# Front section reordered: gated-value projection before the key projection, with x loaded and split in five pieces

A Trainium2 kernel in raw Bass, reviewed for correctness before it was run.

## The reference

~~~python
import jax, jax.numpy as jnp
from jax import lax
import numpy as np
D_MODEL = 1024
BATCH = 1
SEQ = 512
DEPTH = 1
MIX_WIDTH = D_MODEL
A_HEADS = 4
A_WIDTH = MIX_WIDTH // 2
A_HEAD_DIM = A_WIDTH // A_HEADS
CHUNK = 128
B_WIDTH = MIX_WIDTH - A_WIDTH
CONV_WIDTH = 3
IN_WIDTH = 2 * A_WIDTH + 3 * B_WIDTH
MEM_LEN = 256
X_HEADS = 4
X_HEAD_DIM = D_MODEL // X_HEADS
PEER_HEADS = 8
N_KEYS = 128
N_EXPERTS = N_KEYS * N_KEYS
PEER_TOPK = 16
D_KEY = 256
HALF_KEY = D_KEY // 2
PEER_BLOCK = 128
LN_EPS = 1e-5
DN_ALPHA = (2 * DEPTH) ** 0.25
DN_BETA = (8 * DEPTH) ** -0.25
kernel_name = "hybrid_sgu_shortconv_xattn_peer_deepnorm"
def _layernorm(x, g, b):
    xf = x.astype(jnp.float32)
    mu = jnp.mean(xf, axis=-1, keepdims=True)
    var = jnp.mean(jnp.square(xf - mu), axis=-1, keepdims=True)
    y = (xf - mu) * lax.rsqrt(var + LN_EPS) * g.astype(jnp.float32) + b.astype(jnp.float32)
    return y.astype(x.dtype)
def _gelu(x):
    return jax.nn.gelu(x, approximate=False)
def _hybrid_mixer(x, w_in, b_in, sgu_g, sgu_b, w_spatial, b_spatial, conv_w, w_out):
    bsz, seq, _ = x.shape
    z = jnp.einsum('bsd,de->bse', x, w_in) + b_in
    u_a, v_a, h_b, gate_b, gate_c = jnp.split(
        z, [A_WIDTH, 2 * A_WIDTH, 2 * A_WIDTH + B_WIDTH, 2 * A_WIDTH + 2 * B_WIDTH], axis=-1)
    u_a = _gelu(u_a)
    v_a = _gelu(v_a).reshape(bsz, seq // CHUNK, CHUNK, A_HEADS, A_HEAD_DIM)
    v_a = _layernorm(v_a, sgu_g, sgu_b)
    causal = jnp.tril(jnp.ones((CHUNK, CHUNK), dtype=bool))
    ws = jnp.where(causal[None], w_spatial, 0.0)
    mixed = jnp.einsum('hts,bcshd->bcthd', ws, v_a) + b_spatial.T[:, :, None]
    y_a = u_a * mixed.reshape(bsz, seq, A_WIDTH)
    zc = gate_c * h_b
    conv = lax.conv_general_dilated(
        zc, conv_w, window_strides=(1,), padding=((CONV_WIDTH - 1, 0),),
        dimension_numbers=('NWC', 'WIO', 'NWC'), feature_group_count=B_WIDTH)
    y_b = gate_b * conv
    y = jnp.concatenate([y_a, y_b], axis=-1)
    return jnp.einsum('bse,ed->bsd', y, w_out)
def _cross_attention(x, mem, w_q, w_kv, w_o):
    bsz, seq, _ = x.shape
    q = jnp.einsum('bsd,de->bse', x, w_q).reshape(bsz, seq, X_HEADS, X_HEAD_DIM)
    kv = jnp.einsum('bmd,de->bme', mem, w_kv).reshape(bsz, mem.shape[1], 2, X_HEADS, X_HEAD_DIM)
    k, v = kv[:, :, 0], kv[:, :, 1]
    scores = jnp.einsum('bshk,bmhk->bhsm', q, k).astype(jnp.float32) * (X_HEAD_DIM ** -0.5)
    p = jax.nn.softmax(scores, axis=-1).astype(x.dtype)
    o = jnp.einsum('bhsm,bmhk->bshk', p, v).reshape(bsz, seq, D_MODEL)
    return jnp.einsum('bsd,de->bse', o, w_o)
def _peer(x, w_query, sub_keys, w_down, w_up):
    bsz, seq, _ = x.shape
    n_tok = bsz * seq
    xt = x.reshape(n_tok, D_MODEL)
    q = jnp.einsum('td,de->te', xt, w_query).reshape(n_tok, PEER_HEADS, 2, HALF_KEY)
    sc = jnp.einsum('thpk,hpnk->thpn', q, sub_keys).astype(jnp.float32)
    va, ia = lax.top_k(sc[:, :, 0], PEER_TOPK)
    vb, ib = lax.top_k(sc[:, :, 1], PEER_TOPK)
    cand = (va[..., :, None] + vb[..., None, :]).reshape(n_tok, PEER_HEADS, PEER_TOPK * PEER_TOPK)
    top, flat = lax.top_k(cand, PEER_TOPK)
    expert = (jnp.take_along_axis(ia, flat // PEER_TOPK, axis=-1) * N_KEYS
              + jnp.take_along_axis(ib, flat % PEER_TOPK, axis=-1))
    gate = jax.nn.softmax(top, axis=-1).astype(x.dtype)
    n_blk = n_tok // PEER_BLOCK
    hk = PEER_HEADS * PEER_TOPK
    expert = expert.reshape(n_blk, PEER_BLOCK, hk)
    gate = gate.reshape(n_blk, PEER_BLOCK, hk)
    def block(args):
        xb, eb, gb = args
        act = _gelu(jnp.einsum('tkd,td->tk', w_down[eb], xb))
        return jnp.einsum('tk,tkd->td', gb * act, w_up[eb])
    out = lax.map(block, (xt.reshape(n_blk, PEER_BLOCK, D_MODEL), expert, gate))
    return out.reshape(bsz, seq, D_MODEL)
def _normal(k, shape, scale):
    return jax.random.normal(k, shape, jnp.float32) * scale
def setup_inputs(seed: int = 0) -> dict:
    key = jax.random.key(seed)
    ks = jax.random.split(key, 24)
    L, D = DEPTH, D_MODEL
    return {
        "x": _normal(ks[0], (BATCH, SEQ, D), 1.0),
        "mem": _normal(ks[1], (BATCH, MEM_LEN, D), 1.0),
        "w_in": _normal(ks[2], (L, D, IN_WIDTH), D ** -0.5),
        "b_in": _normal(ks[3], (L, IN_WIDTH), 0.02),
        "sgu_g": 1.0 + _normal(ks[4], (L, A_HEADS, A_HEAD_DIM), 0.02),
        "sgu_b": _normal(ks[5], (L, A_HEADS, A_HEAD_DIM), 0.02),
        "w_spatial": _normal(ks[6], (L, A_HEADS, CHUNK, CHUNK), CHUNK ** -0.5),
        "b_spatial": 1.0 + _normal(ks[7], (L, A_HEADS, CHUNK), 0.02),
        "conv_w": _normal(ks[8], (L, CONV_WIDTH, 1, B_WIDTH), CONV_WIDTH ** -0.5),
        "w_mix_out": _normal(ks[9], (L, MIX_WIDTH, D), MIX_WIDTH ** -0.5 * DN_BETA),
        "ln1_g": 1.0 + _normal(ks[10], (L, D), 0.02),
        "ln1_b": _normal(ks[11], (L, D), 0.02),
        "w_xq": _normal(ks[12], (L, D, D), D ** -0.5),
        "w_xkv": jnp.concatenate([_normal(ks[13], (L, D, D), D ** -0.5),
                                  _normal(ks[14], (L, D, D), D ** -0.5 * DN_BETA)], axis=-1),
        "w_xo": _normal(ks[15], (L, D, D), D ** -0.5 * DN_BETA),
        "ln2_g": 1.0 + _normal(ks[16], (L, D), 0.02),
        "ln2_b": _normal(ks[17], (L, D), 0.02),
        "w_pq": _normal(ks[18], (L, D, PEER_HEADS * D_KEY), D ** -0.5),
        "sub_keys": _normal(ks[19], (L, PEER_HEADS, 2, N_KEYS, HALF_KEY), HALF_KEY ** -0.5),
        "w_down": _normal(ks[20], (L, N_EXPERTS, D), D ** -0.5),
        "w_up": _normal(ks[21], (L, N_EXPERTS, D), DN_BETA),
        "ln3_g": 1.0 + _normal(ks[22], (L, D), 0.02),
        "ln3_b": _normal(ks[23], (L, D), 0.02),
    }
def reference(x, mem, w_in, b_in, sgu_g, sgu_b, w_spatial, b_spatial, conv_w, w_mix_out,
              ln1_g, ln1_b, w_xq, w_xkv, w_xo, ln2_g, ln2_b, w_pq, sub_keys, w_down, w_up,
              ln3_g, ln3_b):
    for l in range(DEPTH):
        h = _hybrid_mixer(x, w_in[l], b_in[l], sgu_g[l], sgu_b[l], w_spatial[l], b_spatial[l],
                          conv_w[l], w_mix_out[l])
        x = _layernorm(DN_ALPHA * x + h, ln1_g[l], ln1_b[l])
        h = _cross_attention(x, mem, w_xq[l], w_xkv[l], w_xo[l])
        x = _layernorm(DN_ALPHA * x + h, ln2_g[l], ln2_b[l])
        h = _peer(x, w_pq[l], sub_keys[l], w_down[l], w_up[l])
        x = _layernorm(DN_ALPHA * x + h, ln3_g[l], ln3_b[l])
    return x
_drawn_inputs = setup_inputs
def setup_inputs(seed=0):
    import zlib
    import numpy as np
    out = dict(_drawn_inputs(seed))
    spreads = {}
    factors = {'sgu_g': 3.437, 'sgu_b': 3.823, 'b_spatial': 3.081, 'ln3_g': 2.823, 'ln3_b': 2.91}
    for name, (base, spread) in spreads.items():
        noise = np.random.default_rng([zlib.crc32(name.encode()), seed]).standard_normal(out[name].shape)
        drawn = base * np.exp(spread * noise) if base else spread * noise
        out[name] = __import__('jax').numpy.asarray(drawn.astype(out[name].dtype))
    for name, factor in factors.items():
        out[name] = (out[name] * factor).astype(out[name].dtype)
    return out
~~~

## The kernel before

This version passed the check below.

Parts that the change does not touch are left out, as marked.

~~~python
import concourse.bass as bass
from concourse import mybir
from contextlib import ExitStack
from itertools import accumulate
F32 = mybir.dt.float32
F32R = mybir.dt.float32r
BF16 = mybir.dt.bfloat16
F16 = mybir.dt.float16
U32 = mybir.dt.uint32
ALU = mybir.AluOpType
ACT = mybir.ActivationFunctionType
AX = mybir.AxisListType
P = 128
D = 1024
S = 512
M = 256
KC = D // P
TB = S // P
MB = M // P
AH = 4
XH = 4
XD = D // XH
PH = 8
NK = 128
NS = 2 * PH
TOPK = 16
EPS = 1e-5
ALPHA = 2.0 ** 0.25
HALF = D // 2
NEG = -3.0e38
U_K, U_VA, U_CONV, U_UA, U_MIX, U_V, U_XQ, U_XO, FRONT_UNITS = 0, 8, 12, 24, 28, 36, 44, 52, 60
LN1_ORDER = (2, 3, 0, 1)
XQ_AGAIN = (4, 5, 6, 7, 0, 1, 2, 3)
RING = 4
WARM = 8
class Count:
    def __init__(self, sem):
        self.sem, self.n = sem, 0
    def up(self, ins):
        ins.then_inc(self.sem, 1)
# ... lines 41 to 45 left out
class Ring:
    def __init__(self, nc, ctx, name, t, units):
        self.nc, self.units, self.raw, self.w_hi, self.w_lo = nc, units, t["raw"], t["w_hi"], t["w_lo"]
        self.raw_full = [ctx.enter_context(nc.semaphore(f"{name}_raw_full{i}")) for i in range(RING)]
        self.hi_done = ctx.enter_context(nc.semaphore(f"{name}_hi_done"))
        self.split_done = ctx.enter_context(nc.semaphore(f"{name}_split_done"))
    def load_first(self, sp, s):
        sp.dma_start(self.raw[:, s, :], self.units[s]).then_inc(self.raw_full[s], 16)
    def high_first(self, act, s):
        act.wait_ge(self.raw_full[s], 16)
        self.nc.scalar.activation(self.w_hi[:, s, :], self.raw[:, s, :], ACT.Copy).then_inc(self.hi_done, 1)
    def low_first(self, pool, s):
        pool.wait_ge(self.hi_done, s + 1)
        self.nc.gpsimd.tensor_tensor(self.w_lo[:, s, :], self.raw[:, s, :], self.w_hi[:, s, :].bitcast(F32),
                                     ALU.subtract).then_inc(self.split_done, 1)
def front_parts(nc, sems, t, units, ring, next_ring):
    b_hi, b_lo, ps, ident = t["b_hi"], t["b_lo"], t["ps"], t["ident"]
    ctx = ExitStack()
    with ctx:
        def sb(name, shape, dt=F32):
            return ctx.enter_context(nc.sbuf_tensor(name, shape, dt))
        def sem(name):
            return sems.enter_context(nc.semaphore(name))
        raw, w_hi, w_lo, raw_full, hi_done, split_done = (
            ring.raw, ring.w_hi, ring.w_lo, ring.raw_full, ring.hi_done, ring.split_done)
        with ExitStack() as shared:
            xt_raw, kt, tok = (shared.enter_context(nc.sbuf_tensor(name, shape, F32)) for name, shape in (
# ... lines 73 to 114 left out
            return w_hi[:, u % RING, :], w_lo[:, u % RING, :]
        def pair_bank(b):
            return 2 * ((b + 2) % TB)
        def tokens(pair):
            return slice(pair * S // 2, (pair + 1) * S // 2)
        unit_done = sem("unit_done")
        mem_full = [sem(f"mem_full{i}") for i in range(KC // 2)]
        half_full, half_hi, half_split = sem("half_full"), sem("half_hi"), sem("half_split")
        zero_ready = sem("zero_ready")
        x_full = [sem(f"x_full{i}") for i in range(2)]
        xres_full, par_full, ln1_full, ln2_full = (
            sem("xres_full"), sem("par_full"), sem("ln1_full"), sem("ln2_full"))
        block_done, res_added = sem("block_done"), sem("res_added")
        mem_hi, mem_split, x_hi, x_split = sem("mem_hi"), sem("mem_split"), sem("x_hi"), sem("x_split")
        kt_done = sem("kt_done")
        vhi_done, v_done = sem("vhi_done"), sem("v_done")
        ws_ready = sem("ws_ready")
        va_in, va_gelu, va_ready = sem("va_in"), sem("va_gelu"), sem("va_ready")
        z_read, y_made, yhi_done, y_split = sem("z_read"), sem("y_made"), sem("yhi_done"), sem("y_split")
# ... lines 134 to 136 left out
        q_ready, sc_done, mx_ready, exp_done, p_ready = (
            sem("q_ready"), sem("sc_done"), sem("mx_ready"), sem("exp_done"), sem("p_ready"))
        p_tr, p_hi, p_split = sem("p_tr"), sem("p_hi"), sem("p_split")
        o_done, o_hi, o_split = sem("o_done"), sem("o_hi"), sem("o_split")
        x2_ready, x2_tr, x2_hi, x2_split = sem("x2_ready"), t["x2_tr"], sem("x2_hi"), t["x2_split"]
        xq_done, xo_free = sem("xq_done"), sem("xo_free")
        dve_step = sem("dve_step")
        passed_pool = sem("passed_pool")
        def front_sp(sp):
            sp.dma_start(raw[:, 0, 0:HALF], units[0][:, 0:HALF]).then_inc(half_full, 16)
            for i in range(KC // 2):
                sp.dma_start(kt[:, 2 * i:2 * i + 2, :], t["mem_t"][:, 2 * i:2 * i + 2, :]).then_inc(mem_full[i], 16)
                if i == 0:
                    sp.dma_start(raw[:, 0, HALF:], units[0][:, HALF:]).then_inc(raw_full[0], 16)
            def load_x(i):
                c = slice(i * KC // 2, (i + 1) * KC // 2)
                sp.dma_start(xt_raw[:, c, :], t["x_t"][:, c, :]).then_inc(x_full[i], 16)
            for u in range(1, 2 * RING):
                if u == RING:
                    load_x(0)
                if u == RING + 2:
                    load_x(1)
                if u >= RING:
                    sp.wait_ge(split_done, u + 1 - RING)
                sp.dma_start(raw[:, u % RING, :], units[u]).then_inc(raw_full[u % RING], 16)
            with sp.Fori(2, FRONT_UNITS // RING) as r:
                for s in range(RING):
                    sp.wait_ge(split_done, RING * r + (s + 1 - RING))
                    sp.dma_start(raw[:, s, :], units[bass.ds(RING * r + s, 1)].rearrange("o p n -> (o p) n")
                                 ).then_inc(raw_full[s], 16)
            sp.wait_ge(x1_ready, TB)
            sp.dma_start(lng[:], t["ln2_g"].partition_broadcast(P)).then_inc(ln2_full, 16)
            sp.dma_start(lnb[:], t["ln2_b"].partition_broadcast(P)).then_inc(ln2_full, 16)
            for s in range(RING):
                sp.wait_ge(split_done, FRONT_UNITS + (s + 1 - RING))
                next_ring.load_first(sp, s)
            def store(b):
# ... lines 174 to 177 left out
            for s in range(RING):
                sp.wait_ge(next_ring.split_done, s + 1)
                sp.dma_start(raw[:, s, :], next_ring.units[RING + s]).then_inc(next_ring.raw_full[s], 16)
            store(2)
            store(3)
        def front_pool(pool):
            def split_low(r, s):
                u = RING * r + s
                held(pool, hi_done, u + 1, passed_pool)
                nc.gpsimd.tensor_tensor(w_lo[:, s, :], raw[:, s, :], w_hi[:, s, :].bitcast(F32),
                                        ALU.subtract).then_inc(split_done, 1)
            pool.wait_ge(split_done, U_VA)
            with pool.Fori(U_VA // RING, U_CONV // RING) as r:
                for s in range(RING):
                    split_low(r, s)
            pool.wait_ge(par_full, 16 * 8)
            nc.gpsimd.affine_select(out=wst[:], in_=wst[:], pattern=[[0, AH], [1, P]], compare_op=ALU.is_ge,
                                    fill=0.0, base=0, channel_multiplier=-1).then_inc(ws_ready, 1)
            with pool.Fori(U_CONV // RING, U_XQ // RING + 1) as r:
                for s in range(RING):
                    split_low(r, s)
            for u in range(U_XQ + RING, FRONT_UNITS):
                pool.wait_ge(hi_done, u + 1)
                if u >= U_XO + RING + 2:
                    pool.wait_ge(p_tr, TB)
                hi, lo = parts(u)
                nc.gpsimd.tensor_tensor(lo, raw[:, u % RING, :], hi.bitcast(F32), ALU.subtract).then_inc(split_done, 1)
            for s in range(RING):
                pool.wait_ge(xo_free, s + 1)
                next_ring.low_first(pool, s)
        def front_act(act):
            highs = iter(range(FRONT_UNITS))
            def high_parts(until):
                for u in highs:
                    s = u % RING
                    act.wait_ge(raw_full[s], 16 * (u // RING) + 16)
                    if u >= U_XO + RING:
                        act.wait_ge(sc_done, TB)
                    elif u >= U_XO:
                        act.wait_ge(xq_done, KC + RING + u - U_XO + 1)
                    elif u >= U_XQ + RING:
                        act.wait_ge(unit_done, U_MIX + KC)
                    elif u >= RING:
                        act.wait_ge(unit_done, u - RING + 1)
                    nc.scalar.activation(parts(u)[0], raw[:, s, :], ACT.Copy).then_inc(hi_done, 1)
                    if u + 1 == until:
                        return
            act.wait_ge(half_full, 16)
            nc.scalar.activation(w_hi[:, 0, 0:HALF], raw[:, 0, 0:HALF], ACT.Copy).then_inc(half_hi, 1)
            act.wait_ge(mem_full[0], 16)
            nc.scalar.activation(mem_t_hi[:, 0:2, :], kt[:, 0:2, :], ACT.Copy).then_inc(mem_hi, 1)
            act.wait_ge(raw_full[0], 16)
            nc.scalar.activation(w_hi[:, 0, HALF:], raw[:, 0, HALF:], ACT.Copy).then_inc(hi_done, 1)
            next(highs)
            for i in range(1, KC // 2):
                c = slice(2 * i, 2 * i + 2)
                act.wait_ge(mem_full[i], 16)
                nc.scalar.activation(mem_t_hi[:, c, :], kt[:, c, :], ACT.Copy).then_inc(mem_hi, 1)
            def x_high(i):
                c = slice(i * KC // 2, (i + 1) * KC // 2)
                act.wait_ge(x_full[i], 16)
                nc.scalar.activation(a_hi[:, c, :], xt_raw[:, c, :], ACT.Copy).then_inc(x_hi, 1)
            high_parts(RING)
            x_high(0)
            high_parts(RING + 2)
            x_high(1)
            high_parts(U_VA)
            act.dma_start(bcol[:], t["bcol"]).then_inc(par_full, 16)
            act.dma_start(cw[:], t["cw"]).then_inc(par_full, 16)
            act.dma_start(wst[:], t["wst"]).then_inc(par_full, 16)
            act.dma_start(bias_va[:], t["bias_va"].partition_broadcast(P)).then_inc(par_full, 16)
            act.dma_start(sgu_g[:], t["sgu_g"].partition_broadcast(P)).then_inc(par_full, 16)
            act.dma_start(sgu_b[:], t["sgu_b"].partition_broadcast(P)).then_inc(par_full, 16)
            act.dma_start(bsp[:].rearrange("p h t -> p (h t)"), t["bsp"].partition_broadcast(P)).then_inc(par_full, 16)
            act.dma_start(ident[:], t["eye"]).then_inc(par_full, 16)
            high_parts(U_VA + RING)
            act.dma_start(xres[:], t["x_tok"]).then_inc(xres_full, 16)
            act.dma_start(lng[:], t["ln1_g"].partition_broadcast(P)).then_inc(ln1_full, 16)
            act.dma_start(lnb[:], t["ln1_b"].partition_broadcast(P)).then_inc(ln1_full, 16)
            high_parts(U_VA + 4 + RING)
            for b in range(TB):
                act.wait_ge(va_in, b + 1)
                nc.scalar.activation(tok[:, b, :], tok[:, b, :], ACT.Gelu).then_inc(va_gelu, 1)
            act.wait_ge(var_ready, 1)
            nc.scalar.activation(sd[:], vc[:], ACT.Sqrt).then_inc(sd_ready, 1)
            for j in range(4):
                high_parts(U_CONV + 3 * (j + 1) + RING)
                act.wait_ge(z_read, 3 * j + 3)
                nc.scalar.activation(b_hi[:, 4 + j, :], y_t[:, j % 2, :], ACT.Copy).then_inc(yhi_done, 1)
            for j in range(4):
                act.wait_ge(unit_done, U_UA + j + 1)
                nc.scalar.activation(u_t[:, j, :], ps[:, 4 + j, :], ACT.Gelu,
                                     bias=bcol[:, j:j + 1]).then_inc(u_ready, 1)
# ... lines 271 to 273 left out
            for j in range(4):
                act.wait_ge(y_made, j + 1)
                nc.scalar.activation(b_hi[:, j, :], y_t[:, j % 2, :], ACT.Copy).then_inc(yhi_done, 1)
            high_parts(U_MIX + KC + RING + 1)
            act.wait_ge(var_ready, 2)
            nc.scalar.activation(sd[:, 0:TB], vc[:, 0:TB], ACT.Sqrt).then_inc(sd_ready, 1)
            def x1_high(b):
                act.wait_ge(x1_tr, b + 1)
                nc.scalar.activation(a_hi[:, :, b * P:(b + 1) * P],
                                     ps[:, 2 * b:2 * b + 2, :].rearrange("p a (c j) -> p (a c) j", j=P),
                                     ACT.Copy).then_inc(x1_hi, 1)
            def query_out(n):
                e = n if n < KC else XQ_AGAIN[n - KC]
                act.wait_ge(xq_done, n + 1)
                nc.scalar.activation(q_t[:, e, tokens(n // KC)], ps[:, n % 4, 0:S // 2], ACT.Copy).then_inc(q_ready, 1)
            def exponents(b):
                act.wait_ge(mx_ready, b + 1)
# ... lines 291 to 297 left out
            def probs_high(b):
                act.wait_ge(p_tr, b + 1)
                nc.scalar.activation(b_hi[:, :, b * P:(b + 1) * P],
                                     ps[:, pair_bank(b):pair_bank(b) + 2, :].rearrange("p a (c j) -> p (a c) j", j=P),
                                     ACT.Copy).then_inc(p_hi, 1)
            def o_high(n):
                pair, e = divmod(n, KC)
# ... lines 305 to 310 left out
            def x2_high(b):
                act.wait_ge(x2_tr, b + 1)
                nc.scalar.activation(b_hi[:, :, b * P:(b + 1) * P],
                                     ps[:, pair_bank(b):pair_bank(b) + 2, :].rearrange("p a (c j) -> p (a c) j", j=P),
                                     ACT.Copy).then_inc(x2_hi, 1)
            def next_high(s):
                act.wait_ge(xo_free, s + 1)
# ... lines 318 to 321 left out
            high_parts(U_XQ + RING)
            act.wait_ge(unit_done, U_V + KC)
            for m in range(MB):
                nc.scalar.activation(v_hi[:, m, :], ps[:, 4 + 2 * m:6 + 2 * m, :], ACT.Copy).then_inc(vhi_done, 1)
            for e in range(KC):
                if e < RING:
# ... lines 328 to 366 left out
        def front_pe(pe):
# ... lines 368 to 403 left out
                    ready(i3)
                    part(i3, b0).then_inc(block_done, 1)
                    part(i1, b3).then_inc(unit_done, 1)
                    part(i2, b2)
                    part(i3, b1).then_inc(block_done, 1)
                    part(i2, b3).then_inc(unit_done, 1)
                    part(i3, b2).then_inc(block_done, 1)
                    part(i3, b3).then_inc(unit_done, 1)
            def by_channel(u, bank, x_hi_, x_lo_, tokens=S, halves=None):
                if u:
                    pe.wait_ge(split_done, u + 1)
                else:
                    pe.wait_ge(half_split, 1)
                s = u % RING
                for k in range(KC):
                    if u == 0 and k == KC // 2:
                        pe.wait_ge(split_done, 1)
                    if halves is not None and k % 2 == 0:
                        pe.wait_ge(halves, k // 2 + 1)
                    c = slice(k * P, (k + 1) * P)
                    last = mm3(ps[:, bank, 0:tokens], w_hi[:, s, c], w_lo[:, s, c], x_hi_[:, k, :], x_lo_[:, k, :],
                               k == 0, k == KC - 1)
                last.then_inc(unit_done, 1)
            pe.wait_ge(zero_ready, 1)
            for i in range(WARM):
                nc.tensor.matmul(ps[:, KC - 1, 0:S // 2], zc[:, 0:P], zc[:, 0:S // 2], start=True, stop=True)
            for e in range(KC):
                by_channel(U_K + e, e, mem_t_hi, mem_t_lo, M, halves=mem_split)
            pe.wait_ge(kt_done, 4)
            for u in range(4):
                if u % 2 == 0:
                    pe.wait_ge(x_split, u // 2 + 1)
                pe.wait_ge(split_done, U_VA + u + 1)
                s = (U_VA + u) % RING
                for i in range(2):
                    k = 2 * u + i
                    c = slice(i * HALF, (i + 1) * HALF)
                    for b in range(TB):
                        tk = slice(b * P, (b + 1) * P)
                        last = mm3(ps[:, b, :], a_hi[:, k, tk], a_lo[:, k, tk], w_hi[:, s, c], w_lo[:, s, c],
                                   k == 0, k == KC - 1)
                last.then_inc(unit_done, 1)
            pe.wait_ge(kt_done, KC)
            for u in range(12):
                if u == 4:
                    pe.wait_ge(va_in, TB)
                if u >= KC:
                    pe.wait_ge(z_read, u - KC + 1)
                by_channel(U_CONV + u, (4 + u) % KC, a_hi, a_lo)
            pe.wait_ge(ws_ready, 1)
            pe.wait_ge(z_read, KC)
            pe.wait_ge(va_ready, 1)
            for h in range(AH):
                for b in range(TB):
                    last = nc.tensor.matmul(ps[:, h, b * P:(b + 1) * P], tok[:, b, h * P:(h + 1) * P], wst[:, h, :],
# ... lines 459 to 473 left out
            def query_unit(n):
                e = n if n < KC else XQ_AGAIN[n - KC]
                pe.wait_ge(split_done, U_XQ + e + 1)
                if n >= 4:
                    pe.wait_ge(q_ready, n - 3)
# ... lines 479 to 551 left out
            for i in range(KC):
                pe.wait_ge(split_done, U_XO + i + 1)
                for b in range(2):
                    last = out_part(i, b)
# ... lines 556 to 581 left out
        def front_dve(dve):
# ... lines 583 to 652 left out
            nc.vector.memset(zc[:, 0:S // 2], 0.0).then_inc(zero_ready, 1)
            def mem_low(i):
                c = slice(2 * i, 2 * i + 2)
                dve.wait_ge(mem_hi, i + 1)
                low_part(mem_t_lo[:, c, :], mem_t_hi[:, c, :], kt[:, c, :], mem_split)
            def unit_low(u):
                dve.wait_ge(hi_done, u + 1)
                low_part(w_lo[:, u % RING, :], w_hi[:, u % RING, :], raw[:, u % RING, :], split_done)
            def x_low(i):
                c = slice(i * KC // 2, (i + 1) * KC // 2)
                dve.wait_ge(x_hi, i + 1)
                low_part(a_lo[:, c, :], a_hi[:, c, :], xt_raw[:, c, :], x_split)
            def key_out(e):
                dve.wait_ge(unit_done, U_K + e + 1)
                nc.vector.tensor_copy(kt[:, e, :], ps[:, e, 0:M]).then_inc(kt_done, 1)
            dve.wait_ge(half_hi, 1)
            low_part(w_lo[:, 0, 0:HALF], w_hi[:, 0, 0:HALF], raw[:, 0, 0:HALF], half_split)
            mem_low(0)
            dve.wait_ge(hi_done, 1)
            low_part(w_lo[:, 0, HALF:], w_hi[:, 0, HALF:], raw[:, 0, HALF:], split_done)
            for i in range(1, KC // 2):
                mem_low(i)
            for u in range(1, RING):
                unit_low(u)
            dve.wait_ge(mem_split, KC // 2)
            x_low(0)
            for e in range(RING):
                if e == 2:
                    x_low(1)
                unit_low(RING + e)
                key_out(e)
            for e in range(RING, KC):
                key_out(e)
            dve.wait_ge(par_full, 16 * 8)
            dve.wait_ge(unit_done, U_VA + 4)
            for b in range(TB):
                nc.vector.tensor_tensor(tok[:, b, :], ps[:, b, :], bias_va[:], ALU.add).then_inc(va_in, 1)
            for b in range(TB):
                dve.wait_ge(va_gelu, b + 1)
                for h in range(AH):
                    step.up(nc.vector.bn_stats(bst[:, AH * b + h, :], tok[:, b, h * P:(h + 1) * P]))
            done()
            for i in range(16):
                step.up(nc.vector.bn_aggr(mv[:, i, :], bst[:, i, :]))
            variance_wide()
            inv_std_wide()
            for b in range(TB):
                for h in range(AH):
                    i = AH * b + h
                    c = slice(h * P, (h + 1) * P)
                    step.up(nc.vector.tensor_scalar(tok[:, b, c], tok[:, b, c], mv[:, i, 0:1], rc[:, i:i + 1],
                                                    ALU.subtract, ALU.mult))
            done()
            step.up(nc.vector.tensor_tensor(tok[:], tok[:], sgu_g[:].unsqueeze(1).broadcast_to([P, TB, HALF]), ALU.mult))
            done()
            nc.vector.tensor_tensor(tok[:], tok[:], sgu_b[:].unsqueeze(1).broadcast_to([P, TB, HALF]),
                                    ALU.add).then_inc(va_ready, 1)
            step.up(nc.vector.memset(zc[:, 0:2], 0.0))
            dve.wait_ge(x_split, 2)
            def y_low(n):
                dve.wait_ge(yhi_done, n + 1)
                low_part(b_lo[:, (4 + n) % 8, :], b_hi[:, (4 + n) % 8, :], y_t[:, n % 2, :], y_split)
            for j in range(4):
                dve.wait_ge(unit_done, U_CONV + 3 * j + 1)
                if j:
                    dve.wait_ge(z_read, 3 * j)
                nc.vector.tensor_scalar(h_t, ps[:, (4 + 3 * j) % KC, :], bcol[:, 8 + j:9 + j], None,
                                        ALU.add).then_inc(z_read, 1)
                dve.wait_ge(z_read, 3 * j + 1)
                dve.wait_ge(unit_done, U_CONV + 3 * j + 2)
                nc.vector.scalar_tensor_tensor(out=zc[:, 2:], in0=ps[:, (5 + 3 * j) % KC, :],
                                               scalar=bcol[:, 16 + j:17 + j], in1=h_t,
# ... lines 725 to 733 left out
                if j >= 2:
                    dve.wait_ge(y_split, j - 1)
                dve.wait_ge(unit_done, U_CONV + 3 * j + 3)
                nc.vector.scalar_tensor_tensor(out=y_t[:, j % 2, :], in0=ps[:, (6 + 3 * j) % KC, :],
                                               scalar=bcol[:, 12 + j:13 + j], in1=c_t,
# ... lines 739 to 763 left out
            for i, b in enumerate(LN1_ORDER):
                if i < TB - 1:
                    dve.wait_ge(block_done, i + 1)
                else:
                    dve.wait_ge(unit_done, U_MIX + KC)
                ready = residual(b, 2 * b, b < 2)
                if i:
# ... lines 771 to 874 left out
PAIRS = 64
PAIR_ROWS = ((0, 1, 16, 0), (1, 4, 8, 16), (4, 8, 4, 40), (8, 16, 1, 56))
# ... lines 877 to 962 left out
def score_parts(nc, ctx, t, units, ring, next_ring, room):
    b_hi, b_lo, ps = t["b_hi"], t["b_lo"], t["ps"]
    def sem(name):
        return ctx.enter_context(nc.semaphore(name))
# ... lines 967 to 982 left out
    def scores_sp(sp):
# ... lines 984 to 986 left out
        with sp.Fori(2, rounds) as r:
            for s in range(RING):
                sp.wait_ge(split_done, RING * r + (s + 1 - RING))
                sp.dma_start(raw[:, s, :], units[bass.ds(RING * r + s, 1)].rearrange("o p n -> (o p) n")
                             ).then_inc(raw_full[s], 16)
        for s in range(RING):
            sp.wait_ge(split_done, NS + (s + 1 - RING))
            next_ring.load_first(sp, s)
        for s in range(RING):
            sp.wait_ge(next_ring.split_done, s + 1)
            sp.dma_start(raw[:, s, :], next_ring.units[RING + s]).then_inc(next_ring.raw_full[s], 16)
    def scores_pool(pool):
        def split_low(r, s):
            u = RING * r + s
# ... lines 1001 to 1006 left out
        for s in range(RING):
            pool.wait_ge(unit_done, NS + (s + 1 - RING))
            next_ring.low_first(pool, s)
    def scores_pe(pe):
# ... lines 1011 to 1052 left out
    def scores_act(act):
        def high_part(r, s):
            u = RING * r + s
            act.wait_ge(raw_full[s], 16 * r + 16)
            act.wait_ge(unit_done, u - (RING - 1))
            nc.scalar.activation(w_hi[:, s, :], raw[:, s, :], ACT.Copy).then_inc(hi_done, 1)
        def queries_out(r, s, first):
            u = RING * r + s
            act.wait_ge(unit_done, u + 1)
            if not first:
                act.wait_ge(ss_done, u - (RING - 1))
            nc.scalar.activation(qs[:, s, :], ps[:, 4 + s if first else s, :], ACT.Copy).then_inc(qs_ready, 1)
        for s in range(RING):
            high_part(1, s)
# ... lines 1067 to 1097 left out
DB = TB - 1
DT = DB * P
GB = TB - 1
HK = PH * TOPK
TILES = NK
RT = 8
RJ = 2
HT = RT // 2
GSCALE = 2.0 ** 15
W4 = RING
ACTS = 4
ROWS = 4
LEAD = 11
BLOCK_TILES = 32
CHOICE_TILES = 16
EXP_TILE = 6
TURN_TILE = 14
SPLIT_TILE = 120
ROUNDS = P // RT
HELD = TILES - ACTS
PIECES = 16
STORES = ((0, 1), (2, 3)) + tuple((i,) for i in range(4, PIECES))
HS = 5
GG = 4
KEPT = DB - 1
PB = NK // PIECES
XB = 6
XT = 16
T = DT - XT
XQ = P // XT
XM = HK // XQ
XS = P - XT
XROUNDS = XT // RT
NR = HK + XM
ASK_TILE, DOT_TILE, COEF_TILE = 90, 107, 113
X_ROUND_TILES = (116, 119)
PRODUCT_TILE = 121
BY_BLOCK = 3
ROW_EVERY = 16
GATHERED_NORM = 121
DOWN_BANKS = 2
GATE_BANK = 3
PICK_BANK = 5
# ... lines 1141 to 1148 left out
CHOICE_DOTS = 10
BLOCK_DOTS = tuple(range(1, 17)) + (16,) + tuple(i for i in range(17, 32) for _ in range(1 + (i % 2 == 0 or i == 31)))
X_FIRST = 2 * len(BLOCK_DOTS) + 22
# ... lines 1152 to 1162 left out
def program(nc, t, all_units, out, rings):
# ... lines 1164 to 1167 left out
    with ctx:
        front_sp, front_pool, front_act, front_pe, front_dve = front_parts(nc, ctx, t, all_units, front_ring, query_ring)
        def sb(name, shape, dt=F32):
            return ctx.enter_context(nc.sbuf_tensor(name, shape, dt))
        def sem(name):
            return ctx.enter_context(nc.semaphore(name))
# ... lines 1174 to 1259 left out
        def _(sp):
            front_sp(sp)
            scores_sp(sp)
            def load(u):
                sp.wait_ge(split_done, u - W4 + 1)
                src = t["down_t"][u] if u < TILES else t["up_t"][u - TILES]
                sp.dma_start(raw[:, u % W4, :], src).then_inc(raw_full[u % W4], 16)
            def load_act(j):
                if j >= HS:
# ... lines 1269 to 1327 left out
        @block.gpsimd
        def _(pool):
            front_pool(pool)
            scores_pool(pool)
            def split_low(u):
                s = u % W4
                pool.wait_ge(hi_done, u + 1)
                nc.gpsimd.tensor_tensor(w_lo[:, s, :], raw[:, s, :], w_hi[:, s, :].bitcast(F32),
                                        ALU.subtract).then_inc(split_done, 1)
            def gather(r):
                j = r % ROWS
                if r >= ROWS:
                    pool.wait_ge(row_free, r - ROWS + 1)
                x = extra_row(r)
                if x == 0:
                    pool.wait_ge(x_ids_full, 16)
                m = r - NR if r >= NR else gathered_row(r)
                ids = expert[:, m:m + 1] if x is None else x_expert[:, x:x + 1]
# ... lines 1346 to 1348 left out
            for u in range(TILES):
                if 0 < u < SPLIT_TILE:
                    split_low(u + W4 - 1)
                if u == LEAD:
                    pool.wait_ge(experts_ready, 1)
                for r in range(NR):
                    if min(gathers[r], TILES - 1) == u:
# ... lines 1356 to 1363 left out
        def _(act):
            front_act(act)
            scores_act(act)
            def high_part(u):
                act.wait_ge(raw_full[u % W4], 16 * (u // W4) + 16)
                act.wait_ge(tile_done, u - W4 + 1)
                nc.scalar.activation(w_hi[:, u % W4, :], raw[:, u % W4, :], ACT.Copy).then_inc(hi_done, 1)
            def gelu(u):
                act.wait_ge(tile_done, u + 1)
# ... lines 1373 to 1378 left out
            def gate_out(b, rho):
                for i in range(2):
                    act.wait_ge(half_done, halves * b + 2 * rho + i + 1)
                    c = slice(RT * rho + HT * i, RT * rho + HT * i + HT)
                    nc.scalar.activation(gmat[:, :, c].rearrange("p b j -> p j b"),
                                         ps[:, GATE_BANK + i, :].rearrange("p (j b) -> p j b", j=HT),
                                         ACT.Copy).then_inc(half_free, 1)
            def store_piece(b, i):
                if i == 0:
                    act.wait_ge(half_free, halves * (b + 1))
                act.dma_start(t["gate_d"][b, :, PB * i * P:(PB * i + PB) * P],
                              gmat[:, PB * i:PB * i + PB, :].rearrange("p b j -> p (b j)")).then_inc(gate_stored, 16)
            def h_high(j):
                act.wait_ge(h_ready, 2 * j + 2)
                if j >= 2:
                    act.wait_ge(tile_done, TILES + max(0, j - W4 + 1))
                nc.scalar.activation(h_slot(b_hi, j % W4), h_part(j), ACT.Copy).then_inc(h_hi_done, 1)
            for u in range(TILES):
                gelu(u)
                high_part(u + W4)
                b, i = divmod(u - LEAD, BLOCK_TILES)
                if u == W4 - 1:
                    act.wait_ge(xb_full, 16)
                    act.wait_ge(sc_ready, NS)
                    nc.scalar.activation(ident_h[:], ident[:], ACT.Copy).then_inc(ident_ready, 1)
                    nc.scalar.activation(xb.rearrange("p i (c j) -> p (i c) j", j=P), xb_in, ACT.Copy
                                         ).then_inc(xb_ready, 1)
# ... lines 1406 to 1438 left out
            def moments(i, x):
                junk = rows[:, i, :].rearrange("p (i c) -> p i c", i=2)
                nc.scalar.activation(junk, x, ACT.Copy, accum_out=total[:, i:i + 1]).then_inc(act_step, 1)
                act.wait_ge(act_step, 3 * i - 2)
                nc.scalar.activation(centre[:, i:i + 1], total[:, i:i + 1], ACT.Copy, scale=-1.0 / D
# ... lines 1444 to 1455 left out
        def _(pe):
            front_pe(pe)
            scores_pe(pe)
            def turn_picks(b):
                pe.wait_ge(ident_ready, 1)
                pe.wait_ge(picks_ready, b + 1)
                if b:
                    pe.wait_ge(half_free, halves * b)
                for i in range(4):
                    last = nc.tensor.transpose(cols[:, i, :], picks[:, i].rearrange("p h k -> p (h k)"), ident_h[:])
# ... lines 1466 to 1498 left out
            for u in range(W4, TILES):
# ... lines 1500 to 1508 left out
                if u in X_ROUND_TILES:
                    extra_round(X_ROUND_TILES.index(u))
            pe.wait_ge(half_free, halves * DB)
            def up_part(j, b):
                s = (TILES + j) % W4
# ... lines 1514 to 1537 left out
        def _(dve):
# ... lines 1539 to 1644 left out
            for b in range(DB):
                first = made[0]
                top_experts(nc, step, done, k, b, lambda: dots_until(made[0] + 1),
                            lambda: dve.wait_ge(half_done, halves * b) if b else None,
                            lambda: dve.wait_ge(half_free, halves * b) if b else None, picks)
                dve.wait_ge(exp_out, b + 2)
                gates(nc, step, done, k, gparts[:, 0], GSCALE)
# ... lines 1652 to 1681 left out
            for u in range(tail, TILES):
# ... lines 1683 to 1688 left out
                if u == PRODUCT_TILE:
                    dve.wait_ge(half_free, halves * DB)
                    for j in range(3):
                        product(j)
# ... lines 1693 to 1775 left out
def build(nc, ins, out):
    ctx = ExitStack()
    with ctx:
        def sb(name, shape, dt=F32):
            return ctx.enter_context(nc.sbuf_tensor(name, shape, dt))
        t = dict(ins)
        t["x2_d"] = nc.dram_tensor("x2_d", (TB, P, D), F32, kind="Internal").ap()
        t["act_d"] = nc.dram_tensor("act_d", (TILES, P, DT), F32, kind="Internal").ap()
        t["x_ids_d"] = nc.dram_tensor("x_ids_d", (XT, HK), U32, kind="Internal").ap()
        t["x_act_d"] = nc.dram_tensor("x_act_d", (XT, HK), F32, kind="Internal").ap()
        t["gate_d"] = nc.dram_tensor("gate_d", (KEPT, P, TILES * P), F32, kind="Internal").ap()
        t["ident"] = sb("ident", [P, P])
        t["expert"], t["gate"], t["dn"] = sb("expert", [P, HK], U32), sb("gate", [P, PH, TOPK]), sb("dn", [P, HK])
        t["ps"] = ctx.enter_context(nc.psum_tensor("ps", [P, 8, HALF], F32))
        t["raw"], t["w_hi"], t["w_lo"] = (sb("raw", [P, RING, D]), sb("w_hi", [P, RING, D], F32R),
                                          sb("w_lo", [P, RING, D], F32R))
        t["x2_stored"], t["down_done"] = (ctx.enter_context(nc.semaphore(name)) for name in ("x2_stored", "down_done"))
        t["gelu_done"] = ctx.enter_context(nc.semaphore("gelu3_done"))
        t["x2_tr"], t["x2_split"] = (ctx.enter_context(nc.semaphore(name)) for name in ("x2_tr", "x2_split"))
# ... lines 1795 to 1801 left out
def layout(x, mem, w_in, b_in, sgu_g, sgu_b, w_spatial, b_spatial, conv_w, w_mix_out, ln1_g, ln1_b, w_xq, w_xkv,
# ... lines 1803 to 1805 left out
    def by_rows(w):
        return w.reshape(-1, P, D)
    def by_columns(w):
        return w.reshape(KC, P, -1, P).transpose(2, 1, 0, 3).reshape(-1, P, D)
    w = w_in[0]
    a = D // 2
    va = w[:, a:2 * a].reshape(4, 2, P, a).transpose(0, 2, 1, 3).reshape(4, P, D)
    h, gb, gc = (by_columns(w[:, 2 * a + i * a:2 * a + (i + 1) * a]) for i in range(3))
    conv = np.stack([h, gc, gb], 1).reshape(12, P, D)
    mix = by_rows(w_mix_out[0])
    units = np.concatenate([by_columns(w_xkv[0][:, :D]), va, conv, by_columns(w[:, :a]), mix[KC // 2:], mix[:KC // 2],
                            by_rows(w_xkv[0][:, D:]), by_columns(w_xq[0]), by_rows(w_xo[0]), by_columns(w_pq[0])])
    return {
        "units": units,
        "mem_t": c(mem[0].T.reshape(KC, P, M).transpose(1, 0, 2)),
        "x_t": c(x[0].T.reshape(KC, P, S).transpose(1, 0, 2)),
        "x_tok": c(x[0].reshape(TB, P, D).transpose(1, 0, 2)),
        "bcol": c(b_in[0].reshape(20, P).T),
        "cw": c(conv_w[0][:, 0].reshape(3, 4, P).transpose(2, 0, 1)),
        "wst": c(w_spatial[0].transpose(2, 0, 1)),
# ... lines 1826 to 1835 left out
def kernel(**inputs):
# ... lines 1837 to 1841 left out
    ins = {k[3:]: nc.dram_tensor(k, v.shape, mybir.dt.from_np(v.dtype), kind="ExternalInput").ap()
           for k, v in arrays.items()}
    out = nc.dram_tensor("out", (1, S, D), F32, kind="ExternalOutput").ap()
# ... lines 1845 to 1848 left out
~~~

## The change

The front section now starts with the four value-half units of the gating branch, and the eight key units follow. The x tile arrives in five pieces interleaved with the first weight units, so TensorE can start on the first channel block once half a weight unit and one slice of x are split. Memory loads and parameter loads move behind that start. The key results go to banks 4 to 7 and then 0 to 3, so their evacuation and the bias add on the value half overlap with matmuls.

~~~diff
--- before.py
+++ after.py
@@ -27,9 +27,10 @@
 EPS = 1e-5
 ALPHA = 2.0 ** 0.25
 HALF = D // 2
 NEG = -3.0e38
-U_K, U_VA, U_CONV, U_UA, U_MIX, U_V, U_XQ, U_XO, FRONT_UNITS = 0, 8, 12, 24, 28, 36, 44, 52, 60
+U_VA, U_K, U_CONV, U_UA, U_MIX, U_V, U_XQ, U_XO, FRONT_UNITS = 0, 4, 12, 24, 28, 36, 44, 52, 60
+X_PIECES = (slice(0, 1), slice(1, 2), slice(2, 4), slice(4, 6), slice(6, 8))
 LN1_ORDER = (2, 3, 0, 1)
 XQ_AGAIN = (4, 5, 6, 7, 0, 1, 2, 3)
 RING = 4
 WARM = 8
@@ -120,9 +121,9 @@
         unit_done = sem("unit_done")
         mem_full = [sem(f"mem_full{i}") for i in range(KC // 2)]
         half_full, half_hi, half_split = sem("half_full"), sem("half_hi"), sem("half_split")
         zero_ready = sem("zero_ready")
-        x_full = [sem(f"x_full{i}") for i in range(2)]
+        x_full = [sem(f"x_full{i}") for i in range(len(X_PIECES))]
         xres_full, par_full, ln1_full, ln2_full = (
             sem("xres_full"), sem("par_full"), sem("ln1_full"), sem("ln2_full"))
         block_done, res_added = sem("block_done"), sem("res_added")
         mem_hi, mem_split, x_hi, x_split = sem("mem_hi"), sem("mem_split"), sem("x_hi"), sem("x_split")
@@ -142,23 +143,22 @@
         xq_done, xo_free = sem("xq_done"), sem("xo_free")
         dve_step = sem("dve_step")
         passed_pool = sem("passed_pool")
         def front_sp(sp):
+            def load_x(i):
+                c = X_PIECES[i]
+                sp.dma_start(xt_raw[:, c, :], t["x_t"][:, c, :]).then_inc(x_full[i], 16)
             sp.dma_start(raw[:, 0, 0:HALF], units[0][:, 0:HALF]).then_inc(half_full, 16)
+            load_x(0)
+            sp.dma_start(raw[:, 0, HALF:], units[0][:, HALF:]).then_inc(raw_full[0], 16)
+            load_x(1)
+            for u in range(1, RING):
+                sp.dma_start(raw[:, u, :], units[u]).then_inc(raw_full[u], 16)
+                load_x(u + 1)
             for i in range(KC // 2):
                 sp.dma_start(kt[:, 2 * i:2 * i + 2, :], t["mem_t"][:, 2 * i:2 * i + 2, :]).then_inc(mem_full[i], 16)
-                if i == 0:
-                    sp.dma_start(raw[:, 0, HALF:], units[0][:, HALF:]).then_inc(raw_full[0], 16)
-            def load_x(i):
-                c = slice(i * KC // 2, (i + 1) * KC // 2)
-                sp.dma_start(xt_raw[:, c, :], t["x_t"][:, c, :]).then_inc(x_full[i], 16)
-            for u in range(1, 2 * RING):
-                if u == RING:
-                    load_x(0)
-                if u == RING + 2:
-                    load_x(1)
-                if u >= RING:
-                    sp.wait_ge(split_done, u + 1 - RING)
+            for u in range(RING, 2 * RING):
+                sp.wait_ge(split_done, u + 1 - RING)
                 sp.dma_start(raw[:, u % RING, :], units[u]).then_inc(raw_full[u % RING], 16)
             with sp.Fori(2, FRONT_UNITS // RING) as r:
                 for s in range(RING):
                     sp.wait_ge(split_done, RING * r + (s + 1 - RING))
@@ -185,10 +185,10 @@
                 u = RING * r + s
                 held(pool, hi_done, u + 1, passed_pool)
                 nc.gpsimd.tensor_tensor(w_lo[:, s, :], raw[:, s, :], w_hi[:, s, :].bitcast(F32),
                                         ALU.subtract).then_inc(split_done, 1)
-            pool.wait_ge(split_done, U_VA)
-            with pool.Fori(U_VA // RING, U_CONV // RING) as r:
+            pool.wait_ge(split_done, 2 * RING)
+            with pool.Fori(2, U_CONV // RING) as r:
                 for s in range(RING):
                     split_low(r, s)
             pool.wait_ge(par_full, 16 * 8)
             nc.gpsimd.affine_select(out=wst[:], in_=wst[:], pattern=[[0, AH], [1, P]], compare_op=ALU.is_ge,
@@ -223,39 +223,37 @@
                     if u + 1 == until:
                         return
             act.wait_ge(half_full, 16)
             nc.scalar.activation(w_hi[:, 0, 0:HALF], raw[:, 0, 0:HALF], ACT.Copy).then_inc(half_hi, 1)
-            act.wait_ge(mem_full[0], 16)
-            nc.scalar.activation(mem_t_hi[:, 0:2, :], kt[:, 0:2, :], ACT.Copy).then_inc(mem_hi, 1)
+            def x_high(i):
+                c = X_PIECES[i]
+                act.wait_ge(x_full[i], 16)
+                nc.scalar.activation(a_hi[:, c, :], xt_raw[:, c, :], ACT.Copy).then_inc(x_hi, 1)
+            x_high(0)
             act.wait_ge(raw_full[0], 16)
             nc.scalar.activation(w_hi[:, 0, HALF:], raw[:, 0, HALF:], ACT.Copy).then_inc(hi_done, 1)
             next(highs)
-            for i in range(1, KC // 2):
-                c = slice(2 * i, 2 * i + 2)
-                act.wait_ge(mem_full[i], 16)
-                nc.scalar.activation(mem_t_hi[:, c, :], kt[:, c, :], ACT.Copy).then_inc(mem_hi, 1)
-            def x_high(i):
-                c = slice(i * KC // 2, (i + 1) * KC // 2)
-                act.wait_ge(x_full[i], 16)
-                nc.scalar.activation(a_hi[:, c, :], xt_raw[:, c, :], ACT.Copy).then_inc(x_hi, 1)
-            high_parts(RING)
-            x_high(0)
-            high_parts(RING + 2)
             x_high(1)
-            high_parts(U_VA)
+            for u in range(1, RING):
+                high_parts(u + 1)
+                x_high(u + 1)
             act.dma_start(bcol[:], t["bcol"]).then_inc(par_full, 16)
             act.dma_start(cw[:], t["cw"]).then_inc(par_full, 16)
             act.dma_start(wst[:], t["wst"]).then_inc(par_full, 16)
             act.dma_start(bias_va[:], t["bias_va"].partition_broadcast(P)).then_inc(par_full, 16)
             act.dma_start(sgu_g[:], t["sgu_g"].partition_broadcast(P)).then_inc(par_full, 16)
             act.dma_start(sgu_b[:], t["sgu_b"].partition_broadcast(P)).then_inc(par_full, 16)
             act.dma_start(bsp[:].rearrange("p h t -> p (h t)"), t["bsp"].partition_broadcast(P)).then_inc(par_full, 16)
             act.dma_start(ident[:], t["eye"]).then_inc(par_full, 16)
-            high_parts(U_VA + RING)
+            for i in range(KC // 2):
+                c = slice(2 * i, 2 * i + 2)
+                act.wait_ge(mem_full[i], 16)
+                nc.scalar.activation(mem_t_hi[:, c, :], kt[:, c, :], ACT.Copy).then_inc(mem_hi, 1)
+            high_parts(U_CONV)
             act.dma_start(xres[:], t["x_tok"]).then_inc(xres_full, 16)
             act.dma_start(lng[:], t["ln1_g"].partition_broadcast(P)).then_inc(ln1_full, 16)
             act.dma_start(lnb[:], t["ln1_b"].partition_broadcast(P)).then_inc(ln1_full, 16)
-            high_parts(U_VA + 4 + RING)
+            high_parts(U_CONV + RING)
             for b in range(TB):
                 act.wait_ge(va_in, b + 1)
                 nc.scalar.activation(tok[:, b, :], tok[:, b, :], ACT.Gelu).then_inc(va_gelu, 1)
             act.wait_ge(var_ready, 1)
@@ -409,16 +407,11 @@
                     part(i2, b3).then_inc(unit_done, 1)
                     part(i3, b2).then_inc(block_done, 1)
                     part(i3, b3).then_inc(unit_done, 1)
             def by_channel(u, bank, x_hi_, x_lo_, tokens=S, halves=None):
-                if u:
-                    pe.wait_ge(split_done, u + 1)
-                else:
-                    pe.wait_ge(half_split, 1)
+                pe.wait_ge(split_done, u + 1)
                 s = u % RING
                 for k in range(KC):
-                    if u == 0 and k == KC // 2:
-                        pe.wait_ge(split_done, 1)
                     if halves is not None and k % 2 == 0:
                         pe.wait_ge(halves, k // 2 + 1)
                     c = slice(k * P, (k + 1) * P)
                     last = mm3(ps[:, bank, 0:tokens], w_hi[:, s, c], w_lo[:, s, c], x_hi_[:, k, :], x_lo_[:, k, :],
@@ -426,28 +419,34 @@
                 last.then_inc(unit_done, 1)
             pe.wait_ge(zero_ready, 1)
             for i in range(WARM):
                 nc.tensor.matmul(ps[:, KC - 1, 0:S // 2], zc[:, 0:P], zc[:, 0:S // 2], start=True, stop=True)
-            for e in range(KC):
-                by_channel(U_K + e, e, mem_t_hi, mem_t_lo, M, halves=mem_split)
-            pe.wait_ge(kt_done, 4)
             for u in range(4):
-                if u % 2 == 0:
-                    pe.wait_ge(x_split, u // 2 + 1)
-                pe.wait_ge(split_done, U_VA + u + 1)
+                if u:
+                    pe.wait_ge(x_split, u + 2)
+                    pe.wait_ge(split_done, U_VA + u + 1)
                 s = (U_VA + u) % RING
                 for i in range(2):
+                    if u == 0:
+                        pe.wait_ge(x_split, i + 1)
+                        if i:
+                            pe.wait_ge(split_done, 1)
+                        else:
+                            pe.wait_ge(half_split, 1)
                     k = 2 * u + i
                     c = slice(i * HALF, (i + 1) * HALF)
                     for b in range(TB):
                         tk = slice(b * P, (b + 1) * P)
                         last = mm3(ps[:, b, :], a_hi[:, k, tk], a_lo[:, k, tk], w_hi[:, s, c], w_lo[:, s, c],
                                    k == 0, k == KC - 1)
                 last.then_inc(unit_done, 1)
-            pe.wait_ge(kt_done, KC)
+            for e in range(KC):
+                if e >= 4:
+                    pe.wait_ge(va_in, e - 3)
+                by_channel(U_K + e, (4 + e) % KC, mem_t_hi, mem_t_lo, M, halves=mem_split)
             for u in range(12):
-                if u == 4:
-                    pe.wait_ge(va_in, TB)
+                if u < KC:
+                    pe.wait_ge(kt_done, u + 1)
                 if u >= KC:
                     pe.wait_ge(z_read, u - KC + 1)
                 by_channel(U_CONV + u, (4 + u) % KC, a_hi, a_lo)
             pe.wait_ge(ws_ready, 1)
@@ -658,36 +657,34 @@
             def unit_low(u):
                 dve.wait_ge(hi_done, u + 1)
                 low_part(w_lo[:, u % RING, :], w_hi[:, u % RING, :], raw[:, u % RING, :], split_done)
             def x_low(i):
-                c = slice(i * KC // 2, (i + 1) * KC // 2)
+                c = X_PIECES[i]
                 dve.wait_ge(x_hi, i + 1)
                 low_part(a_lo[:, c, :], a_hi[:, c, :], xt_raw[:, c, :], x_split)
             def key_out(e):
                 dve.wait_ge(unit_done, U_K + e + 1)
-                nc.vector.tensor_copy(kt[:, e, :], ps[:, e, 0:M]).then_inc(kt_done, 1)
+                nc.vector.tensor_copy(kt[:, e, :], ps[:, (4 + e) % KC, 0:M]).then_inc(kt_done, 1)
             dve.wait_ge(half_hi, 1)
             low_part(w_lo[:, 0, 0:HALF], w_hi[:, 0, 0:HALF], raw[:, 0, 0:HALF], half_split)
-            mem_low(0)
+            x_low(0)
             dve.wait_ge(hi_done, 1)
             low_part(w_lo[:, 0, HALF:], w_hi[:, 0, HALF:], raw[:, 0, HALF:], split_done)
-            for i in range(1, KC // 2):
-                mem_low(i)
+            x_low(1)
             for u in range(1, RING):
                 unit_low(u)
-            dve.wait_ge(mem_split, KC // 2)
-            x_low(0)
+                x_low(u + 1)
+            for i in range(KC // 2):
+                mem_low(i)
             for e in range(RING):
-                if e == 2:
-                    x_low(1)
                 unit_low(RING + e)
-                key_out(e)
-            for e in range(RING, KC):
-                key_out(e)
             dve.wait_ge(par_full, 16 * 8)
             dve.wait_ge(unit_done, U_VA + 4)
             for b in range(TB):
                 nc.vector.tensor_tensor(tok[:, b, :], ps[:, b, :], bias_va[:], ALU.add).then_inc(va_in, 1)
+            dve.wait_ge(mem_split, KC // 2)
+            for e in range(KC):
+                key_out(e)
             for b in range(TB):
                 dve.wait_ge(va_gelu, b + 1)
                 for h in range(AH):
                     step.up(nc.vector.bn_stats(bst[:, AH * b + h, :], tok[:, b, h * P:(h + 1) * P]))
@@ -707,9 +704,9 @@
             done()
             nc.vector.tensor_tensor(tok[:], tok[:], sgu_b[:].unsqueeze(1).broadcast_to([P, TB, HALF]),
                                     ALU.add).then_inc(va_ready, 1)
             step.up(nc.vector.memset(zc[:, 0:2], 0.0))
-            dve.wait_ge(x_split, 2)
+            dve.wait_ge(x_split, len(X_PIECES))
             def y_low(n):
                 dve.wait_ge(yhi_done, n + 1)
                 low_part(b_lo[:, (4 + n) % 8, :], b_hi[:, (4 + n) % 8, :], y_t[:, n % 2, :], y_split)
             for j in range(4):
@@ -1812,9 +1809,9 @@
     va = w[:, a:2 * a].reshape(4, 2, P, a).transpose(0, 2, 1, 3).reshape(4, P, D)
     h, gb, gc = (by_columns(w[:, 2 * a + i * a:2 * a + (i + 1) * a]) for i in range(3))
     conv = np.stack([h, gc, gb], 1).reshape(12, P, D)
     mix = by_rows(w_mix_out[0])
-    units = np.concatenate([by_columns(w_xkv[0][:, :D]), va, conv, by_columns(w[:, :a]), mix[KC // 2:], mix[:KC // 2],
+    units = np.concatenate([va, by_columns(w_xkv[0][:, :D]), conv, by_columns(w[:, :a]), mix[KC // 2:], mix[:KC // 2],
                             by_rows(w_xkv[0][:, D:]), by_columns(w_xq[0]), by_rows(w_xo[0]), by_columns(w_pq[0])])
     return {
         "units": units,
         "mem_t": c(mem[0].T.reshape(KC, P, M).transpose(1, 0, 2)),
~~~

## The check

The check is the build for the chip, then a run in the instruction-level simulator with its race detector on. The run must end, and the outputs must be finite and agree with the reference within bounds. The ways it can end:

A. it passes
B. a data race: two accesses to the same memory (SBUF, PSUM or DRAM) that nothing orders, a PSUM bank conflict among them
C. a semaphore race: a wait that different increments can meet, or an increment or clear that is not ordered with a wait and can change what the wait sees
D. deadlock or hang: instructions wait on each other for ever, whether the build finds the cycle, the simulator stops, or the run times out
E. NaN or inf turns up in an output or on the way
F. wrong values: finite, but they differ from the reference by more than the check allows
G. a read of memory that was never written or still holds another tile's data, or an access out of bounds
H. the build refuses the kernel: no space, an operand or instruction that the hardware rules do not allow, or a check of the builder such as low-precision accumulation
I. the chip stops the program with an error

## The review, before the run

**Unit numbering.** `U_VA, U_K, U_CONV = 0, 4, 12` matches `np.concatenate([va, by_columns(...), conv, ...])`, with 4, 8 and 12 units. TensorE consumes them in that order, so `unit_done` n still means units 0..n-1 are consumed. ScalarE's `act.wait_ge(unit_done, u - RING + 1)` therefore still guards each `w_hi` slot.

**Unit 0 in halves.** The `va` layout puts channel block k=2u+i in half i.
- For i=0 TensorE waits `x_split` 1 and `half_split` 1.
- For i=1 it waits `x_split` 2 and `split_done` 1.
- Both halves of `w_lo` and `w_hi` are covered through `half_hi` and `hi_done`.

**x pieces.** The pieces cover k = 0, 1, 2–3, 4–5 and 6–7.
- Units 1 to 3 wait `x_split` 3, 4 and 5, which are exactly the pieces they read.
- Each piece has its own `x_full`. ScalarE and VectorE visit pieces 0..4 in the same order.
- The wait before the conv temporaries rises from 2 to `len(X_PIECES)`, so `xt_raw` is fully read by then.

**Weight ring.** VectorE produces splits 1..8 and GpSimd starts after `split_done` reaches `2 * RING`. Its first loop is `Fori(2, 3)`, covering units 8..11. SP refills units 4..7 after `split_done` 1..4, and its dynamic loop still starts at r=2. No unit is split twice or skipped. `next(highs)` consumes unit 0, and each `high_parts(u + 1)` then takes one unit.

**PSUM banks.**
- The value half accumulates in banks 0..3.
- Key units e=0..3 use banks 4..7. The warm-up matmuls in bank 7 are earlier on TensorE.
- Key units e=4..7 use banks 0..3 after `va_in` 1..4, one wait per bank released by the bias add.
- Conv unit u<8 writes bank (4+u)%8 after `kt_done` u+1, and `key_out(u)` reads that same bank. Units 8..11 still wait `z_read`.
- No two engines share a bank without a wait.

**`kt` holds raw memory, then keys.** ScalarE reads are ordered by `mem_hi` and VectorE reads by `mem_split`. VectorE waits `mem_split` 4 before the first `key_out`. `mem_t_lo` reaches TensorE through `halves=mem_split`.

**Deadlock trace.** VectorE reaches `unit_low(7)`, which needs `hi_done` 8 and so `unit_done` 4. The value units supply that, and all their inputs were split earlier on VectorE. The bias add then needs only `par_full`, issued by ScalarE before any unit-4 work.

Keys e=0..3 need splits 5..8 and give `unit_done` 8, which frees ScalarE up to unit 11. GpSimd splits 8..11. Keys e=4..7 need `va_in`, which VectorE has issued before it blocks in `key_out`. They bring `unit_done` to 12, which satisfies `high_parts(U_CONV + RING)`. ScalarE then runs the Gelu that VectorE's statistics need. There is no cycle.

**Least trusted place.** The parameter DMAs now issue after unit 3's high part, without the old implied `unit_done` 4. They would race only if a destination shared bytes with early buffers such as `zc`. The allocations are in lines not shown. The obvious early buffers (memory tiles, x, ring) were also live at the old issue point, so sharing with them would have failed before. `xres` and the norm parameters still follow `unit_done` 8, which now implies `x_split` 5 and `mem_split` 4.

**Other.** Three more semaphores are allocated, and the total against the 256 on the core, of which some are reserved, is not visible; exhaustion looks unlikely. Shapes of one-block slices stay three-dimensional. The arithmetic per output is the same, so numerics do not move.

Chances: A 91%, B 3%, C 1%, D 2%, E 0.5%, F 1%, G 0.5%, H 1%, I 0%.

Forecast: A

## The result

The version passed the check. It also gave the right result on a Trainium2 chip.

## Which parts matter

Each of these was run through the same check:

- the change without its part at lines 413 to 439 (from `if u:`) of the kernel before: deadlocked ("DeadlockException: Deadlock detected! / simulate(): machine quiescent with 10 timeline(s) still parked — deadlock: /   core 0 I-1433: parked on SemWait { wait: SyncWait { sync_type: semaphore, id: 110, ant_name: Some("front_split_done"), wait_mode: sem_ge_imm, wait_value: Some(8), wait_reg: None }, receive_overhead_ns: 8 }")
- the change without its part at lines 446 to 685 (from `pe.wait_ge(kt_done, KC)`) of the kernel before: deadlocked ("DeadlockException: Deadlock detected! / simulate(): machine quiescent with 18 timeline(s) still parked — deadlock: /   core 0 I-14277: parked on SemWait { wait: SyncWait { sync_type: semaphore, id: 109, ant_name: Some("front_hi_done"), wait_mode: sem_ge_imm, wait_value: Some(5), wait_reg: None }, receive_overhead_ns: 7 }")

## Why

The change has to renumber the weight units consistently on five engines, keep the four-slot ring moving, and reuse each PSUM bank only after its reader. The passing run shows that all of this holds together. The two runs with a part left out show how tight the ring order is.

**Ring order.** `U_VA, U_K = 0, 4` and `np.concatenate([va, by_columns(...), conv, ...])` put the value units first, and TensorE now consumes units 0 to 3 and then 4 to 11. ScalarE refills slot 0 with unit 4 only after `act.wait_ge(unit_done, u - RING + 1)`, that is `unit_done` 1. So the first unit TensorE consumes must be one of those that need no earlier consumption.

The run without lines 413 to 439 breaks this. There the keys are still TensorE's first use of weights, with `U_K` now 4.
- TensorE's first key waits for `split_done` 5.
- VectorE supplies that in `unit_low(4)`, but must first pass `hi_done` 5.
- ScalarE must first pass `unit_done` 1 for unit 4, and TensorE gives that only after its first unit.

The run deadlocked. The one printed waiter, `front_split_done` at 8, fits GpSimd's `pool.wait_ge(split_done, 2 * RING)`, a bystander of this cycle.

**x pieces ahead of unit 4.** TensorE's unit 0 waits `x_split` 1 and 2, and units 1 to 3 wait 3, 4 and 5. The new VectorE code issues all five `x_low` before `unit_low(RING + e)`.

The run without lines 446 to 685 keeps the old VectorE order, where `x_low(1)` stands after `unit_low(4)`.
- TensorE, in the second half of unit 0, waits for `x_split` 2.
- VectorE would give it in `x_low(1)`, but stands earlier, at `unit_low(4)`, waiting for `hi_done` 5.
- ScalarE stands at unit 4 waiting for `unit_done` 1, which TensorE gives at the end of unit 0.

The printed waiter, `front_hi_done` at 5, is exactly VectorE's wait. That variant also has no key matmuls in front of `pe.wait_ge(kt_done, KC)`, but it stops before that could matter.

**PSUM banks.** Keys e=0..3 write banks 4 to 7, which nothing but the earlier warm-up used. Keys e=4..7 write banks 0 to 3 after `pe.wait_ge(va_in, e - 3)`, one bias add per bank. Conv unit u<8 writes bank `(4 + u) % KC` after `kt_done` u+1, and `key_out(u)` reads that same bank. The dropped `va_in` TB wait is covered by the keys' waits. Omitting one of the `va_in` waits, or the `kt_done` wait of one of conv units 0 to 3, would let TensorE overwrite a bank under a VectorE read; not run.

**`kt` reuse.** `dve.wait_ge(mem_split, KC // 2)` stands before the first `key_out`, so the subtractions have read the raw memory tile before the keys replace it. Dropping it: not run.

**GpSimd's start.** The literal `2 * RING` and `Fori(2, ...)` replace expressions in `U_VA`. With `U_VA` now 0, the old text would have started GpSimd at unit 0 and counted units 0 to 7 twice in `split_done`; not run.

**Not settled.** Both runs remove large parts and stop near unit 4, so neither tests the finer bank waits or `dve.wait_ge(x_split, len(X_PIECES))` singly. The buffer allocations are left out, so freedom from races between aliased buffers rests on the pass of the race detector. No speed is shown.

## On a chip

This version also gave the right result on a Trainium2 chip, so its values are confirmed there; neither result shows whether the front section became faster. The Trainium skill's DMA page says that only the full count on a semaphore means the data has landed, and in the code the x and memory pieces each have their own semaphore while `par_full` is waited for at its total of `16 * 8`.

## The review in hindsight

The forecast was right. The deciding step was the deadlock trace: it followed `unit_low(7)` to `hi_done` 8 to `unit_done` 4, and stated of the value units that "all their inputs were split earlier on VectorE". Both left-out-part runs fail at this kind of link, at unit 4, one through TensorE's order and one through VectorE's.

One step was thinner than it reads. The review said `xres` and the norm parameters follow `unit_done` 8, "which now implies `x_split` 5 and `mem_split` 4". It did not say what that count no longer implies. Before the change, eight finished units meant all eight key units; now they are four value units and four key units, so TensorE still has to read `mem_t_hi` and `mem_t_lo` for keys e=4..7. `mem_split` 4 covers the subtractions only. Likewise `tok` is now written by the bias add while key matmuls are still to come, where formerly all keys had been evacuated. Whether any of these buffers share bytes is in lines left out, and the pass shows no race in this build.

## What to carry to other kernels

When the order of work through a ring of slots changes, follow the first refill round the whole circle: consumer, splitter, rounder and back to the consumer. Both deadlocks here closed at the first unit past the ring, because one engine kept an old order for the first units while the others had the new one. In each engine's code, place everything a unit needs ahead of that engine's first wait that depends on that unit being consumed. A deadlock report may print a bystander, so find the cycle by putting each engine's waits in code order.
